# A change to a kernel

A Trainium2 kernel in raw Bass. Each change is traced through the code before it is run; then its result is given, and at the end why.

## The inputs

From the reference program:

~~~python
D_MODEL = 1024
BATCH = 1
SEQ = 256
DEPTH = 2
N_A_LAYERS = DEPTH // 2
N_B_LAYERS = DEPTH - N_A_LAYERS
SSM_EXPAND = 2
D_INNER = SSM_EXPAND * D_MODEL
SSM_HEAD_DIM = 64
SSM_HEADS = D_INNER // SSM_HEAD_DIM
SSM_GROUPS = 4
SSM_STATE = 128
CONV_WIDTH = 4
CHUNK = 256
CONV_DIM = D_INNER + 2 * SSM_GROUPS * SSM_STATE
SSM_IN_DIM = D_INNER + CONV_DIM + SSM_HEADS
MLA_HEADS = 16
QK_NOPE = 64
QK_ROPE = 32
V_HEAD = 64
Q_LORA = 384
KV_LORA = 256
ROPE_BASE = 10000.0
Q_BLOCK = 128
MLA_IN_DIM = Q_LORA + MLA_HEADS * V_HEAD
EPS = 1e-6
MIX_WIDTH = D_MODEL
ATT_WIDTH = MIX_WIDTH // 2
FOURIER_WIDTH = MIX_WIDTH - ATT_WIDTH
N_HEADS = 8
HEAD_DIM = ATT_WIDTH // (2 * N_HEADS)
V_HEAD_DIM = 2 * HEAD_DIM
N_FGROUPS = 4
FGROUP_DIM = FOURIER_WIDTH // N_FGROUPS
IN_COLS = 3 * ATT_WIDTH + FOURIER_WIDTH
D_FF = ((8 * D_MODEL + 3 * 256 - 1) // (3 * 256)) * 256
LN_EPS = 1e-5
SUBLN_EPS = 1e-5
ALPHA = (2.0 * DEPTH) ** 0.25
BETA = (8.0 * DEPTH) ** -0.25
LAMBDA_STD = 0.1
def setup_inputs(seed=0):
    out = dict(first_inputs(seed))
    for name, value in second_inputs(seed + 1).items():
        if name != "x":
            out[name + "_2"] = value
    return out
def setup_inputs(seed=0):
    import zlib
    import numpy as np
    out = dict(_drawn_inputs(seed))
    spreads = {}
    factors = {'g_pre': 4.7,
     'ssm_conv_b': 4.995,
     'ssm_g_out': 7.182,
     'kv_g_in': 8.0,
     'kv_g_latent': 8.0,
     'mla_g_q': 8.0,
     'g_final': 5.251,
     'ln_in_g_2': 5.166,
     'ln_in_b_2': 3.84,
     'lam_params_2': 2.725,
     'subln_g_2': 40.258,
     'b_f_2': 35.855,
     'ln1_g_2': 3.946,
     'ln1_b_2': 3.719,
     'ln2_g_2': 3.865,
     'ln2_b_2': 10.217}
    for name, (base, spread) in spreads.items():
        noise = np.random.default_rng([zlib.crc32(name.encode()), seed]).standard_normal(out[name].shape)
        drawn = base * np.exp(spread * noise) if base else spread * noise
        out[name] = __import__('jax').numpy.asarray(drawn.astype(out[name].dtype))
    for name, factor in factors.items():
        out[name] = (out[name] * factor).astype(out[name].dtype)
    return out
~~~

## The kernel

This version passes the check below. Parts that the changes do not touch are left out, as marked.

~~~python
import math
from contextlib import ExitStack
import numpy as np
import concourse.bass as bass
from concourse import mybir
F32 = mybir.dt.float32
F32R = mybir.dt.float32r
I32 = mybir.dt.int32
ACT = mybir.ActivationFunctionType
ALU = mybir.AluOpType
AX = mybir.AxisListType.X
P = 128
S = 256
T = S // P
D = 1024
KT = D // P
DEPTH = 2
D_INNER, SSM_HEADS, SSM_GROUPS, SSM_STATE, SSM_HD = 2048, 32, 4, 128, 64
CONV_DIM, CONV_W = D_INNER + 2 * SSM_GROUPS * SSM_STATE, 4
HPG = SSM_HEADS // SSM_GROUPS
GW = D_INNER // SSM_GROUPS
MH, NOPE, ROPE, VH = 16, 64, 32, 64
QKD = NOPE + ROPE
HR = ROPE // 2
Q_LORA, KV_LORA = 384, 256
EPS = 1e-6
NH, HD, VD = 8, 32, 64
ATT_W = 512
NG, GD = 4, 128
D_FF = 2816
# ... lines 31 to 34 left out
RAW, SPL = 3, 4
AHEAD = 3
DT_AT, CUM_AT, CB_AT = 1, 7, 9
FF_UNITS = D_FF // S
def lambda_init(layer):
    return 0.8 - 0.6 * math.exp(-0.3 * layer)
# ... lines 41 to 50 left out
    plan = [("bc", i) for i in range(4)] + [("xs", i) for i in range(8)]
# ... lines 52 to 78 left out
X_USES = score_bank_uses()
# ... lines 80 to 87 left out
NU = len(UNITS)
UNIT = {name: n for n, name in enumerate(UNITS)}
# ... lines 90 to 99 stand in the diff
    plan += [(("y", g, j), "v") for g in range(SSM_GROUPS) for j in range(2)]
    plan += [(("h1", t, b), "v") for t in range(T) for b in range(2)]
    plan += [(("ckv", 0), "v"), (("cq", 0), "v"), (("cq", 1), "v")]
    plan += [(("qk", 0), "a"), (("qk", 1), "a")]
    for h in range(MH):
# ... lines 105 to 108 left out
        plan += [(("pt", h), "v")]
    plan += [(("o", 3), "v")]
# ... lines 111 to 121 stand in the diff
    return plan
FILLS = fill_plan()
FILL = {name: n for n, (name, _) in enumerate(FILLS)}
def emptied(n):
    by = FILLS[n][1]
    return by, sum(1 for _, e in FILLS[:n + 1] if e == by)
TAB, TAB_W = {}, 0
for _name, _w in (("ident", P), ("tri", P), ("mask3", 3 * P), ("causal", 3 * P), ("dist", T * S),
                  ("cos_s", T * S), ("sin_s", T * S), ("cos_c", P), ("nsin_c", P), ("inv", HR),
                  ("q_scale", 4)):
    TAB[_name] = (TAB_W, TAB_W + _w)
# ... lines 133 to 144 stand in the diff
    with ExitStack() as ctx:
        def sb(name, shape, dt=F32):
            return ctx.enter_context(nc.sbuf_tensor(name, shape, dt))
        def sem(name):
            return ctx.enter_context(nc.semaphore(name))
# ... lines 150 to 152 left out
        ahi = sb("ahi", [P, KT, S], F32R)
        alo = sb("alo", [P, KT, S], F32R)
        bhi = sb("bhi", [P, KT, S], F32R)
        blo = sb("blo", [P, KT, S], F32R)
        res = sb("res", [P, T, D])
# ... lines 158 to 169 left out
        arena = sb("arena", [P, 13312])
        ps = ctx.enter_context(nc.psum_tensor("ps", [P, 8, 512], F32))
        G = [ps[:, i, :] for i in range(4)]
        X = [ps[:, 4 + i, :] for i in range(2)]
# ... lines 174 to 179 stand in the diff
            return vec[:, VEC[name][0] + i:VEC[name][0] + i + n]
        def rowv(name):
            return row[:, ROW[name][0]:ROW[name][1]]
        ident = const("ident")
        tri = const("tri")
        at = [0]
        def scal(n):
            at[0] += n
            assert at[0] <= 960
            return small[:, at[0] - n:at[0]]
# ... lines 190 to 204 left out
        oss = scal(2 * NH)
        ors = scal(2 * NH)
# ... lines 207 to 213 stand in the diff
        bct = arena[:, 9728:11776].rearrange("p (k c) -> p k c", k=8)
        mring = arena[:, 9728:9728 + MR * S].rearrange("p (r c) -> p r c", r=MR)
# ... lines 216 to 224 left out
        xn = arena[:, 0:2048].rearrange("p (t c) -> p t c", t=T)
# ... lines 226 to 237 left out
        ptr = arena[:, 12032:12800].rearrange("p (r c) -> p r c", r=2)
        rtmp = arena[:, 12800:13312]
# ... lines 240 to 254 stand in the diff
        ws_done, dt_t, narrow_out, krope_psum = (
            sem("ws_done"), sem("dt_t"), sem("narrow_out"), sem("krope_psum"))
        x_in = [sem(f"x_in{t}") for t in range(T)]
        ident_in, tab_in, vec_in, wf_in = sem("ident_in"), sem("tab_in"), sem("vec_in"), sem("wf_in")
        row_in, pos_in, wsm_in = sem("row_in"), sem("pos_in"), sem("wsm_in")
        w_loaded = [sem(f"w_loaded{i}") for i in range(RAW)]
        w_hi, w_lo_v, w_lo_p, w_used = sem("w_hi"), sem("w_lo_v"), sem("w_lo_p"), sem("w_used")
        par_in = [sem("par_in0"), sem("par_in1")]
        tp_full = sem("tp_full")
        tp_hi = sem("tp_hi")
        tp_v, tp_a = sem("tp_v"), sem("tp_a")
# ... lines 266 to 269 left out
        xn_done = sem("xn_done")
# ... lines 271 to 284 left out
        acc_psum, acc_read, lead_t0 = sem("acc_psum"), sem("acc_read"), sem("lead_t0")
# ... lines 286 to 290 left out
        q_rope, k_rope = sem("q_rope"), sem("k_rope")
        s_psum, s_max, p_done = sem("s_psum"), sem("s_max"), sem("p_done")
        o_psum, o_gated = sem("o_psum"), sem("o_gated")
        r_final = sem("r_final")
# ... lines 295 to 300 stand in the diff
        ln_mv, ln_rs, ln_done = sem("ln_mv"), sem("ln_rs"), sem("ln_done")
# ... lines 302 to 308 left out
            def until(self, name, ahead=AHEAD):
                while self.n < min(UNIT[name] + 1 + ahead, NU):
                    self.one(self.n)
                    self.n += 1
        def made(eng, name):
            eng.wait_ge(w_used, UNIT[name] + 1)
        def wait_emptied(eng, f):
            by, n = emptied(f)
            eng.wait_ge(tp_v if by == "v" else tp_a, n)
# ... lines 318 to 345 left out
        def _(pe):
# ... lines 347 to 404 left out
            def fill(name):
                f = FILL[name]
                if f >= 4:
                    wait_emptied(pe, f - 2)
                return bank_of(f)
            def turn_pair(name, src, c0, n=2):
                bank = fill(name)
                for k in range(n):
                    for t in range(T):
                        tr = pe.transpose(bank[:, k * S + t * P:k * S + (t + 1) * P],
                                          src[:, t, c0 + k * P:c0 + (k + 1) * P], ident)
                tr.then_inc(tp_full, 1)
# ... lines 417 to 425 left out
            def keep_busy(bank, n):
                for _ in range(n):
                    pe.matmul(bank, ones[:, :], ones[:, :].unsqueeze(1).to_broadcast([P, 4, P]),
                              start=True, stop=True)
            def narrow_turn(bank, c0):
                for t in range(T):
                    tr = pe.transpose(bank[:, c0 + t * 32:c0 + (t + 1) * 32],
                                      cumt[:, t * P:(t + 1) * P], ident[0:32, 0:32])
                return tr
# ... lines 435 to 443 stand in the diff
                bank = fill(("xs", i))
                for t in range(T):
                    for k in range(2):
                        tr = pe.transpose(bank[:, t * S + k * P:t * S + (k + 1) * P],
                                          xsf[:, i % 2, k, t * P:(t + 1) * P], ident)
                tr.then_inc(tp_full, 1)
            def group_products(g):
# ... lines 451 to 456 left out
                pe.matmul(X[g % 2][:, S:S + P], bct[:, g, P:S], bct[:, 4 + g, P:S], start=True,
                          stop=True, skip_group_check=True).then_inc(cb_psum, 1)
# ... lines 459 to 594 left out
            def half_products(name, t, b, ah, al, kts, bank, first, last):
                s_ = first_half_ready(name)
                c = slice(b * 512, (b + 1) * 512)
                for i, k in enumerate(kts):
                    rest_ready(name, (i + 1) * D)
                    wh = whi[:, s_, i * D:(i + 1) * D][:, c]
                    wl = wlo[:, s_, i * D:(i + 1) * D][:, c]
                    h_ = ah[:, k, t * P:(t + 1) * P]
                    l_ = al[:, k, t * P:(t + 1) * P]
                    pe.matmul(bank, h_, wh, start=first and i == 0, stop=False, skip_group_check=True)
                    pe.matmul(bank, h_, wl, start=False, stop=False, skip_group_check=True)
# ... lines 606 to 612 stand in the diff
                for t, b, n in order:
                    name, kts, ready = names[n]
                    if t == 0 and b == 0:
                        ready()
# ... lines 617 to 628 stand in the diff
                for n, (name, kts, ready) in enumerate(names[:whole]):
# ... lines 630 to 636 stand in the diff
                    bank = fill((*name, t, b))
                    for k in range(4):
                        c = (4 * b + k) * P
                        tr = pe.transpose(bank[:, k * P:(k + 1) * P], res[:, t, c:c + P], ident)
                    tr.then_inc(tp_full, 1)
            def y_ready(i):
                def ready():
                    wait_emptied(pe, FILL["y", i // 2, i % 2])
# ... lines 645 to 657 left out
            def turn_tile_when(name, t):
                n = 2 * name[1] + (0 if name[0] == "h" else 1)
# ... lines 660 to 666 stand in the diff
                                     i == 0, i == 1)
            for t in range(T):
                wait_emptied(pe, FILL["h1", t, 1])
                mm = tile_products(("ckv", 0), t, ahi, alo, range(KT), KT, KV_LORA, [G[t]], True, True)
# ... lines 671 to 674 left out
                else:
                    mm.then_inc(w_used, 1)
            narrow(X[0][0:32, 0:S], ahi, alo, slice(32, 64)).then_inc(ckv_psum, 1)
            cq_tile(0, 1).then_inc(w_used, 1)
            pe.wait_ge(narrow_out, 2)
            narrow_turn(X[1], 0).then_inc(krope_psum, 1)
# ... lines 681 to 835 left out
            o_half(3, 0, 1).then_inc(acc_psum, 1)
# ... lines 837 to 842 stand in the diff
                for t in range(T):
                    pe.wait_ge(acc_read, 4 * acc + 2 * (t + 1))
# ... lines 845 to 860 stand in the diff
                    if n < 32:
# ... lines 862 to 881 left out
                    for j, (a, b) in enumerate(steps):
                        mm = pe.matmul(o, a, b, start=(first and j == 0), stop=(last and j == 2),
                                       skip_group_check=True)
                    if done:
                        mm.then_inc(w_used, 1)
# ... lines 887 to 892 stand in the diff
                        pe.wait_ge(ds_max, 2 * NH * l + 2 * h)
                    for t in range(T):
                        for c in range(2):
                            n = 2 * h + c
                            rr = slice(n % 4 * HD, (n % 4 + 1) * HD)
                            mm = pe.matmul(X[c][:, t * S:(t + 1) * S],
                                           qkt[rr, n // 4, t * P:(t + 1) * P], qkt[rr, 4 + n // 4, :],
                                           start=True, stop=True, skip_group_check=True)
                            if t == T - 1:
# ... lines 902 to 928 stand in the diff
                    for k in range(T):
                        for t in range(T):
                            tr = pe.transpose(bank[:, k * S + t * P:k * S + (t + 1) * P],
                                              dar[:, h % 2, t, k * P:(k + 1) * P], ident)
                    tr.then_inc(tp_full, 1)
                def diff_pv(h):
                    wait_emptied(pe, FILL["dpt", l, h])
                    o = slice(h * VD, (h + 1) * VD)
                    for t in range(T):
                        for k in range(T):
                            mm = pe.matmul(G[2 + t][:, o],
                                           dpt[:, h % 2, k * S + t * P:k * S + (t + 1) * P],
                                           v2[:, k, o], start=(k == 0), stop=(k == T - 1),
                                           skip_group_check=True)
                    mm.then_inc(do_psum, 1)
# ... lines 944 to 947 left out
                for h in range(NH + 1):
# ... lines 949 to 958 left out
                    if h >= 1:
# ... lines 960 to 982 stand in the diff
                def gate_up(j):
                    for i in range(2):
                        if i == 0:
                            pe.wait_ge(gu_done, T * (FF_UNITS * l + max(j, 3) - (j == 2) * 2))
                        streamed(("gu", l, j, i), ahi, alo, range(4 * i, 4 * i + 4), 4, 512,
                                 [[X[0]], [X[1]]], i == 0, i == 1)
                def ff_turn(j):
                    pe.wait_ge(gu_done, T * (FF_UNITS * l + j + 1))
# ... lines 991 to 995 left out
                for j in range(2, FF_UNITS):
                    gate_up(j)
                    ff_turn(j - 1)
                    if j < FF_UNITS - 1:
                        if j == 2:
                            pe.wait_ge(acc_read, 4 * (3 + 2 * l))
                        name, kts = down(j - 2)
                        wait_emptied(pe, FILL["ff", l, j - 2])
                        streamed(name, bhi, blo, kts, 2, D, [[G[0], G[2]], [G[1], G[3]]], j == 2, False)
                def last_ready(d):
                    def ready():
                        wait_emptied(pe, FILL["ff", l, d])
                    return ready
                tail = [(*down(d), last_ready(d)) for d in range(FF_UNITS - 3, FF_UNITS)]
# ... lines 1010 to 1016 stand in the diff
            def link(ins):
                step[0] += 1
                ins.then_inc(act_step, 1)
                act.wait_ge(act_step, step[0])
            def split_one(u):
                act.wait_ge(w_loaded[u % RAW], 16 * (u // RAW + 1))
                if u >= SPL:
                    act.wait_ge(w_used, u - SPL + 1)
# ... lines 1025 to 1059 left out
            def halves_hi(name, dst, k0, gain=None, n=2, also=None):
                f = FILL[name]
                act.wait_ge(tp_full, f + 1)
                bank = bank_of(f)
                if gain is None:
                    ins = act.copy(dst[:, k0:k0 + n, :], bank[:, 0:n * S].rearrange("p (k c) -> p k c", k=n))
                else:
                    for d_, k_, g_, i_ in [(dst, k0, *gain)] + (also or []):
                        for k in range(n):
                            ins = act.activation(d_[:, k_ + k, :], bank[:, k * S:(k + 1) * S],
                                                 ACT.Identity, scale=vcol(g_, i_ + k))
                ins.then_inc(tp_hi, 1)
# ... lines 1072 to 1274 left out
            for h in range(MH):
# ... lines 1276 to 1292 left out
                if h == 7:
                    act.wait_ge(half_done, T)
                    for t in range(T):
                        part_ready(("gate", 3), t, 6)
                        act.activation(gb[:, t, 512:1024], G[2 + t], ACT.Tanh, scale=half_scale[:, t:t + 1]
                                       ).then_inc(gate_tanh, 1)
# ... lines 1299 to 1304 stand in the diff
            split.until(("vu", 0, 0), 0)
            squares(N_F, lambda t: res[:, t, :], D, lambda t: act.wait_ge(acc_read, 4 + 2 * (t + 1)),
                    lambda t: first_hi() if t == 0 else None)
            dscale = HD ** -0.5
            for l in range(DEPTH):
                if l:
                    split.until(("vu", l, 0), 0)
                    tile_hi(("h", l), 0)
# ... lines 1313 to 1326 stand in the diff
                    if i < 2:
                        for j in range(2):
                            ins = act.activation(qkt[:, 2 * i + j, :], bank[:, j * S:(j + 1) * S], ACT.Identity,
                                                 scale=const("q_scale")[:, 2 * i + j:2 * i + j + 1])
# ... lines 1331 to 1337 left out
                def probs(n):
                    act.wait_ge(ds_max, 2 * NH * l + n + 1)
                    m = nmax[:, 2 * (n % 2):2 * (n % 2) + 2]
                    h, c = n // 2, n % 2
                    for t in range(T):
                        s_ = (h * 2 + c) * T + t
                        ins = act.activation(dpr[:, h % 2, c, t, :], dsr[:, n % 2, t, :], ACT.Exp,
                                             bias=m[:, t:t + 1], scale=-1.0,
# ... lines 1346 to 1360 stand in the diff
                    if h >= 2:
                        act.wait_ge(do_psum, NH * l + h - 1)
                    act.copy(dpt[:, h % 2, :], TP[f % 2]).then_inc(tp_a, 1)
                probs(0)
                probs(1)
                for h in range(NH + 1):
                    if h + 1 < NH:
                        if h >= 1:
                            act.wait_ge(da_done, NH * l + h)
# ... lines 1370 to 1380 left out
                    if h == 5:
                        made(act, ("vu", l, 3))
                        for t in range(T):
# ... lines 1384 to 1399 stand in the diff
                    stage_split(("gu", l, j, 1))
                    made(act, ("gu", l, j, 1))
                    if j >= 2:
                        act.wait_ge(gu_done, T * (FF_UNITS * l + j - 1))
# ... lines 1404 to 1413 left out
        def _(dve):
            step = [0]
            def link(ins):
                step[0] += 1
                ins.then_inc(dve_step, 1)
                dve.wait_ge(dve_step, step[0])
# ... lines 1420 to 1442 left out
            def halves_lo(name, hi, lo, k0, gain=None, n=2, also=None):
                f = FILL[name]
                dve.wait_ge(tp_hi, HI_COUNT[f])
                bank = bank_of(f)
                if gain is None:
                    ins = dve.tensor_tensor(lo[:, k0:k0 + n, :],
                                            bank[:, 0:n * S].rearrange("p (k c) -> p k c", k=n),
                                            hi[:, k0:k0 + n, :].bitcast(F32), ALU.subtract)
                else:
                    for h_, l_, k_, g_, i_ in [(hi, lo, k0, *gain)] + (also or []):
                        for k in range(n):
                            ins = dve.scalar_tensor_tensor(
                                l_[:, k_ + k, :], bank[:, k * S:(k + 1) * S], vcol(g_, i_ + k),
                                h_[:, k_ + k, :].bitcast(F32), ALU.mult, ALU.subtract)
                ins.then_inc(tp_v, 1)
# ... lines 1458 to 1495 left out
            def trig_second():
# ... lines 1497 to 1501 left out
                for l in range(DEPTH):
# ... lines 1503 to 1510 stand in the diff
                for t in range(T):
# ... lines 1512 to 1590 left out
            def mixw(h):
                dve.wait_ge(e_done, h + 1)
                m = mring[:, h % MR, :].rearrange("p (t c) -> p t c", t=T)
                c = cbm[:, h // HPG, :].rearrange("p (b c) -> p b c", b=3)[:, 0:3:2, :]
                dve.tensor_tensor(m, m, c, ALU.mult).then_inc(m_done, 1)
# ... lines 1596 to 1606 left out
            def y_out(g):
                dve.wait_ge(y_head, (g + 1) * HPG)
                b = ((G[2], G[3]), (TP[0], TP[1]))[g % 2]
# ... lines 1610 to 1619 stand in the diff
                    y_out(p // 4 - 1)
# ... lines 1621 to 1660 left out
            def add_half(n, t, b, name, scale, dst):
                if (t, b) == (1, 1):
                    made(dve, name)
# ... lines 1664 to 1670 stand in the diff
                    f = FILL[(*name, t, b)]
                    dve.wait_ge(tp_hi, HI_COUNT[f])
                    a = (slice(None), slice(4 * b, 4 * b + 4), slice(t * P, (t + 1) * P))
                    dve.tensor_tensor(alo[a], TP[f % 2].rearrange("p (k c) -> p k c", k=4),
                                      ahi[a].bitcast(F32), ALU.subtract).then_inc(tp_v, 1)
# ... lines 1676 to 1855 left out
            centre(0, 0)
# ... lines 1857 to 1868 stand in the diff
                dve.wait_ge(lead_t0, 2 * l + 1)
                dve.tensor_copy(v2[:, 0, :], G[2]).then_inc(v_done, 1)
                split.until(("qk", l, 2), 0)
                made(dve, ("vu", l, 1))
                dve.tensor_copy(v2[:, 1, :], G[3]).then_inc(v_done, 1)
                for i in QK_ORDER[:2]:
                    split.until(("qk", l, i))
                def scores_max(n):
                    dve.wait_ge(ds_psum, 2 * NH * l + n + 1)
                    if n >= 2:
                        dve.wait_ge(dp_done, 2 * NH * l + n - 1)
# ... lines 1880 to 1885 left out
                    ins.then_inc(ds_max, 1)
                def combine(h):
                    dve.wait_ge(dp_done, 2 * NH * l + 2 * h + 2)
                    if h >= 2:
                        dve.wait_ge(tp_full, FILL["dpt", l, h - 2] + 1)
# ... lines 1891 to 1894 left out
                    for t in range(T):
                        ins = dve.scalar_tensor_tensor(dar[:, h % 2, t, :], dpr[:, h % 2, 1, t, :],
                                                       cf[:, t:t + 1], dpr[:, h % 2, 0, t, :],
# ... lines 1898 to 1908 stand in the diff
                    if h + 1 < NH:
# ... lines 1910 to 1915 left out
                    if h < NH:
# ... lines 1917 to 1922 stand in the diff
                    link(dve.tensor_tensor(
                        o_, G[2 + t].rearrange("p (h w) -> p h w", w=VD),
                        drc.rearrange("p (h c t) -> p h c t", c=2, t=T)[:, :, 0, t].unsqueeze(2).to_broadcast([P, NH, VD]), ALU.mult))
# ... lines 1926 to 1943 stand in the diff
                norm_half(acc, 0, 0, out_unit)
# ... lines 1945 to 1949 left out
                tile_lo(("hm", l), 0)
# ... lines 1951 to 1956 left out
                tile_lo(("hm", l), 1)
# ... lines 1958 to 1981 left out
                if more:
# ... lines 1983 to 1994 stand in the diff
                    norm_half(acc, 1, 1, out_unit)
# ... lines 1996 to 1999 left out
        def _(pool):
            step = [0]
            def link(ins):
                step[0] += 1
                ins.then_inc(pool_step, 1)
                pool.wait_ge(pool_step, step[0])
# ... lines 2006 to 2091 left out
HI_COUNT, _n = {}, 0
for _f, (_name, _by) in enumerate(FILLS):
    if _by == "v" and _name[0] != "pt":
        _n += 1
    HI_COUNT[_f] = _n
# ... lines 2097 to 2120 left out
def kernel(**inputs):
# ... lines 2122 to 2131 left out
        kind, i = name[0], name[-1]
        if kind in ("bc", "xs"):
# ... lines 2134 to 2164 left out
    def features(v):
        return v.reshape(-1, P).T
    cw = g["ssm_conv_w"][0].reshape(CONV_W, 24, P).transpose(2, 1, 0).reshape(P, -1)
# ... lines 2168 to 2177 stand in the diff
    wf = g["w_f_2"].transpose(2, 0, 1, 3)
    params = np.stack([g["g_final"], g["ln_in_g_2"], g["ln_in_b_2"]]
# ... lines 2180 to 2197 left out
~~~

## The check

Each version is built for the chip and then run in the instruction-level simulator with its race detector on. The run must end, and the outputs must be finite and agree with the reference within bounds. A version can fail by a data race, a semaphore race, a deadlock, NaN or inf, wrong values, a read of memory that it has not written, or a refusal by the build. The simulator fills memory that was never written with NaN and refuses most reads of bytes that still belong to an earlier tile.

## Change 1, to the kernel above

~~~diff
--- before.py
+++ after.py
@@ -90,10 +90,14 @@
 D_SPLITS = {0: ("qk", 1), 1: ("qk", 3), 2: ("vu", 2), 4: ("vu", 3), 6: ("w_o", 2)}
 def side_pieces(h):
     return (0, 12, 22, 32, 36, 40, 44)[h + 2] if h < 5 else 48
+F_ORDER = [("pq", 0), ("pq", 1), ("fy", 0), ("pq", 2), ("fy", 1), ("pq", 3), ("fy", 2), ("fy", 3)]
+F_END = {6: 2, 7: 4, 8: 6, 9: 7, 10: 8}
 def fourier_steps(h):
-    return {6: [("pq", 0), ("f", 0)], 7: [("pq", 1), ("fy", 0), ("f", 1)],
-            8: [("pq", 2), ("fy", 1), ("f", 2)],
-            9: [("pq", 3), ("fy", 2), ("f", 3), ("fy", 3)]}.get(h, [])
+    return F_ORDER[F_END.get(h - 1, 0):F_END[h]] if h in F_END else []
+def fourier_count(kind, g):
+    return F_ORDER.index((kind, g)) + 1
+def copied_count(g):
+    return sum(1 for k_, _ in F_ORDER[:fourier_count("pq", g)] if k_ == "pq")
 def fill_plan():
     plan = [(("x", j), "v") for j in range(4)]
     plan += [(("xs", i), "a") for i in range(8)]
@@ -111,11 +115,8 @@
     for l in range(DEPTH):
         plan += [(("h", l, t, b), "v") for t in range(T) for b in range(2)]
         for h in range(NH + 1):
-            for kind, g in fourier_steps(h):
-                plan += [((kind, l, g), "v" if kind == "fy" else "a")]
             if h >= 1:
                 plan += [(("dpt", l, h - 1), "a")]
-        plan += [((kind, l, g), "v" if kind == "fy" else "a") for kind, g in fourier_steps(NH + 1)]
         plan += [(("do", l, j), "v") for j in range(2)]
         plan += [(("hm", l, t, b), "v") for t in range(T) for b in range(2)]
         plan += [(("ff", l, j), "v") for j in range(FF_UNITS)]
@@ -133,12 +134,12 @@
     TAB_W += _w
 VEC, VEC_W = {}, 0
 for _name, _w in (("conv_w", 24 * CONV_W), ("conv_b", 24), ("g_pre0", KT), ("g_pre1", KT),
-                  ("g_out", 16), ("kv_g", KT), ("g_lat", 2), ("g_q", 3), ("b_f", DEPTH * 4)):
+                  ("g_out", 16), ("kv_g", KT), ("g_lat", 2), ("g_q", 3), ("b_f", DEPTH * 4),
+                  ("subln", DEPTH * 2)):
     VEC[_name] = (VEC_W, VEC_W + _w)
     VEC_W += _w
 ROW, ROW_W = {}, 0
-for _name, _w in (("a_log", 32), ("dt_bias", 32), ("d_skip", 32), ("lam", DEPTH * 4 * HD),
-                  ("subln", DEPTH * VD)):
+for _name, _w in (("a_log", 32), ("dt_bias", 32), ("d_skip", 32), ("lam", DEPTH * 4 * HD)):
     ROW[_name] = (ROW_W, ROW_W + _w)
     ROW_W += _w
 def build(nc, x, wstream, tables, vecs, rows, pos, wsmall, wf, params, out):
@@ -174,6 +175,9 @@
         TP = [ps[:, 6 + i, :] for i in range(2)]
         def bank_of(f):
             return (TP + X)[f] if f < 4 else TP[f % 2]
+        FB = [G[0], G[1], X[0], X[1]]
+        def acc_bank(n, t, b):
+            return X[t] if n in (2, 4) and b == 1 else G[2 * b + t]
         def const(name):
             return tab[:, TAB[name][0]:TAB[name][1]]
         def vcol(name, i, n=1):
@@ -207,7 +211,6 @@
         bst = scal(24)
         mv = scal(4)
         half_scale = scal(T)
-        subg = scal(DEPTH * VD)
         zb = arena[:, 0:4096].rearrange("p (t c) -> p t c", t=T)
         xsb = arena[:, 4096:8192].rearrange("p (t c) -> p t c", t=T)
         cbm = arena[:, 8192:9728].rearrange("p (g c) -> p g c", g=SSM_GROUPS)
@@ -240,15 +243,15 @@
         qkt = arena[:, 0:2048].rearrange("p (k c) -> p k c", k=8)
         v2 = arena[:, 2048:3072].rearrange("p (t c) -> p t c", t=T)
         u2 = arena[:, 3072:4096].rearrange("p (t c) -> p t c", t=T)
-        pqr = arena[:, 4096:4608]
-        ftr = arena[:, 4608:4864]
+        cw = arena[:, 4096:5120].rearrange("p (q k) -> p q k", q=2)
+        pqr = arena[:, 11776:12800].rearrange("p (r k) -> p r k", r=2)
         dpr = arena[:, 5120:7168].rearrange("p (r c t k) -> p r c t k", r=2, c=2, t=T)
         dar = arena[:, 7168:8192].rearrange("p (r t k) -> p r t k", r=2, t=T)
         dpt = arena[:, 8192:9216].rearrange("p (r k) -> p r k", r=2)
         dsr = arena[:, 9216:10240].rearrange("p (r t k) -> p r t k", r=2, t=T)
         od = arena[:, 10240:11264].rearrange("p (t c) -> p t c", t=T)
         osq = arena[:, 11264:11776]
-        wfs = arena[:, 12800:13312].rearrange("p (g c) -> p g c", g=NG)
+        wfs = arena[:, 12800:13312]
         sgr = arena[:, 0:1024].rearrange("p (r t c) -> p r t c", r=2, t=T)
         hfr = arena[:, 1024:2048].rearrange("p (r t c) -> p r t c", r=2, t=T)
         xsum = arena[:, 2048:4096].rearrange("p (t c) -> p t c", t=T)
@@ -295,6 +298,8 @@
         qk_done, v_done, u_done = (sem("qk_done"), sem("v_done"), sem("u_done"))
         ds_psum, ds_max, dp_done, da_done = sem("ds_psum"), sem("ds_max"), sem("dp_done"), sem("da_done")
         do_psum, do_ss, do_rs, do_done = sem("do_psum"), sem("do_ss"), sem("do_rs"), sem("do_done")
+        f_full, f_copied, fy_hi, fy_lo = sem("f_full"), sem("f_copied"), sem("fy_hi"), sem("fy_lo")
+        f_fold, cw_done = sem("f_fold"), sem("cw_done")
         lam_exp = sem("lam_exp")
         lam_pre = sem("lam_pre")
         lam_done = sem("lam_done")
@@ -435,9 +440,15 @@
             pe.wait_ge(const_set, 1)
             keep_busy(G[3], 7)
             pe.wait_ge(ident_in, 16)
-            pe.wait_ge(xn_done, T)
-            for j in range(4):
-                turn_pair(("x", j), xn, 2 * j * P)
+            for t in range(T):
+                pe.wait_ge(xn_done, t + 1)
+                for j in range(4):
+                    bank = bank_of(FILL["x", j])
+                    for k in range(2):
+                        tr = pe.transpose(bank[:, k * S + t * P:k * S + (t + 1) * P],
+                                          xn[:, t, (2 * j + k) * P:(2 * j + k + 1) * P], ident)
+                    if t == T - 1:
+                        tr.then_inc(tp_full, 1)
             keep_busy(G[3], 3)
             def xs_turn(i):
                 pe.wait_ge(conv_act, 2 * (4 + i) + 2)
@@ -606,7 +617,7 @@
                     mm = pe.matmul(bank, l_, wh, start=False, stop=last and i == len(kts) - 1,
                                    skip_group_check=True)
                 return mm
-            def acc_tail(names, n0, ah_of, between):
+            def acc_tail(stage, names, n0, ah_of, between):
                 last = len(names) - 1
                 order = [(0, b, n) for b in range(2) for n in range(n0, last)] + [(0, 0, last), (0, 1, last)]
                 order += [(1, b, n) for b in range(2) for n in range(n0, last + 1)]
@@ -617,12 +628,12 @@
                     if (t, b, n) in between:
                         between[t, b, n]()
                     ah, al = ah_of(n)
-                    mm = half_products(name, t, b, ah, al, kts, G[2 * b + t], n == 0, n == last)
+                    mm = half_products(name, t, b, ah, al, kts, acc_bank(stage, t, b), n == 0, n == last)
                     if t == 1 and b == 1:
                         mm.then_inc(w_used, 1)
                     elif n == last:
                         mm.then_inc(acc_psum, 1)
-            def acc_units(names, ah_of, first_wait, skew, between):
+            def acc_units(stage, names, ah_of, first_wait, skew, between):
                 first_wait()
                 whole = len(names) - skew
                 banks = [[G[0], G[2]], [G[1], G[3]]]
@@ -630,7 +641,7 @@
                     ready()
                     ah, al = ah_of(n)
                     streamed(name, ah, al, kts, 2, D, banks, n == 0, False)
-                acc_tail(names, whole, ah_of, between)
+                acc_tail(stage, names, whole, ah_of, between)
             def turn_tile(name, t, half_ready):
                 for b in range(2):
                     half_ready(b)
@@ -660,7 +671,7 @@
                 turn_tile(name, t, lambda b: pe.wait_ge(ln_done, 2 * T * n + 2 * t + b + 1))
             def h1_turn(t):
                 turn_tile(("h1",), t, lambda b: pe.wait_ge(acc_read, 2 * t + b + 1))
-            acc_units(y_units, lambda n: (bhi, blo) if n < 4 else (ahi, alo), banks_free, 2,
+            acc_units(0, y_units, lambda n: (bhi, blo) if n < 4 else (ahi, alo), banks_free, 2,
                       {(1, 1, 6): lambda: h1_turn(0)})
             def cq_tile(i, t):
                 return tile_products(("cq", i), t, ahi, alo, range(4 * i, 4 * i + 4), 4, Q_LORA, [G[2 + t]],
@@ -837,6 +848,7 @@
             o_half(3, 1, 0).then_inc(acc_psum, 1)
             o_half(1, 1, 1)
             o_half(2, 1, 1)
+            keep_busy(X[0], 2)
             turn_tile_when(("h", 0), 0)
             o_half(3, 1, 1)
             def lead_units(names, fills, banks, acc):
@@ -845,16 +857,27 @@
                     for i, name in enumerate(names):
                         if i < 2:
                             wait_emptied(pe, FILL[(*fills, t, i)])
-                        if t == 0 and i == (3 if len(names) == 4 else 1):
+                        if t == 0 and i == 3:
                             turn_tile_when(fills, 1)
                         mm = tile_products(name, t, ahi, alo, range(4 * (i % 2), 4 * (i % 2) + 4), 4, 512,
                                            [banks[i // 2][t]], i % 2 == 0, i % 2 == 1)
                         if t == T - 1:
                             mm.then_inc(w_used, 1)
-                    if t == 0:
-                        mm.then_inc(lead_t0, 1)
             for l in range(DEPTH):
-                lead_units([("vu", l, 0), ("vu", l, 1)], ("h", l), [[G[2], G[3]]], 1 + 2 * l)
+                def v_products(i, t):
+                    wait_emptied(pe, FILL["h", l, t, i])
+                    return tile_products(("vu", l, i), t, ahi, alo, range(4 * i, 4 * i + 4), 4, 512, [G[2 + t]],
+                                         i == 0, i == 1)
+                pe.wait_ge(acc_read, 4 * (1 + 2 * l) + 2)
+                v_products(0, 0)
+                keep_busy(X[0], 2)
+                turn_tile_when(("h", l), 1)
+                pe.wait_ge(wf_in, 16 * (l + 1))
+                for q, name in enumerate(("cos_c", "nsin_c")):
+                    pe.matmul(X[q], const(name), wfs, start=True, stop=True).then_inc(f_fold, 1)
+                v_products(0, 1).then_inc(w_used, 1)
+                v_products(1, 0).then_inc(lead_t0, 1)
+                v_products(1, 1).then_inc(w_used, 1)
                 turned(("qk", l, 0), ahi, alo, G[0])
                 turned(("qk", l, 2), ahi, alo, G[1])
                 def side_piece(n):
@@ -887,6 +910,7 @@
                 def diff_scores(h):
                     if h == 0:
                         pe.wait_ge(qk_done, 4 * l + 2)
+                        pe.wait_ge(cw_done, 2 * l + 2)
                     if h == NH // 2:
                         pe.wait_ge(qk_done, 4 * l + 4)
                     if h >= 1:
@@ -902,27 +926,25 @@
                                 mm.then_inc(ds_psum, 1)
                 def fourier(kind, g):
                     cs, ss = (const(n_).rearrange("p (k c) -> p k c", k=T) for n_ in ("cos_s", "sin_s"))
-                    bank = fill((kind, l, g))
+                    bank = FB[g]
                     if kind == "pq":
-                        pe.wait_ge(u_done, T * (l + 1))
+                        if g == 0:
+                            pe.wait_ge(u_done, T * (l + 1))
+                        if g == 2:
+                            pe.wait_ge(ds_max, 2 * NH * (l + 1))
                         for q, m in enumerate((cs, ss)):
                             for k in range(T):
                                 mm = pe.matmul(bank[:, q * S:(q + 1) * S],
                                                u2[:, k, g * GD:(g + 1) * GD], m[:, k, :],
                                                start=(k == 0), stop=(k == T - 1),
                                                skip_group_check=True)
-                    elif kind == "f":
-                        wait_emptied(pe, FILL["pq", l, g])
-                        pe.matmul(bank[:, 0:S], const("cos_c"), pqr[:, 0:S], start=True, stop=False,
-                                  skip_group_check=True)
-                        mm = pe.matmul(bank[:, 0:S], const("nsin_c"), pqr[:, S:2 * S], start=False,
-                                       stop=True, skip_group_check=True)
                     else:
-                        pe.wait_ge(wf_in, 16 * (l + 1))
-                        wait_emptied(pe, FILL["f", l, g])
-                        mm = pe.matmul(bank[:, 0:S], wfs[:, g, :], ftr, start=True, stop=True,
-                                       skip_group_check=True)
-                    mm.then_inc(tp_full, 1)
+                        pe.wait_ge(f_copied, NG * l + copied_count(g))
+                        for q in range(2):
+                            mm = pe.matmul(bank[:, 0:S], cw[:, q, g * GD:(g + 1) * GD],
+                                           pqr[:, g % 2, q * S:(q + 1) * S], start=(q == 0), stop=(q == 1),
+                                           skip_group_check=True)
+                    mm.then_inc(f_full, 1)
                 def diff_pt(h):
                     pe.wait_ge(da_done, NH * l + h + 1)
                     bank = fill(("dpt", l, h))
@@ -960,23 +982,34 @@
                         diff_pt(h - 1)
                     if h >= 2:
                         diff_pv(h - 2)
-                diff_pv(NH - 1)
+                def w_o_half(i, t, b):
+                    pe.wait_ge(fy_lo, NG * l + (2 if i == 2 and b == 0 else 4))
+                    mm = half_products(("w_o", l, i), t, b, bhi, blo, (2 * i, 2 * i + 1),
+                                       acc_bank(2 + 2 * l, t, b), i == 2, False)
+                    if (t, b) == (1, 1):
+                        mm.then_inc(w_used, 1)
                 for kind, g in fourier_steps(NH + 1):
                     fourier(kind, g)
-                def o_banks():
-                    pe.wait_ge(u_done, T * (l + 1))
-                    pe.wait_ge(do_ss, T * (l + 1))
+                w_o_half(2, 0, 0)
+                for kind, g in fourier_steps(NH + 2):
+                    fourier(kind, g)
+                diff_pv(NH - 1)
+                w_o_half(2, 1, 0)
+                for t in range(T):
+                    w_o_half(2, t, 1)
+                for b in range(2):
+                    for t in range(T):
+                        w_o_half(3, t, b)
                 def o_ready(i):
                     def ready():
-                        if i == 3:
+                        if i == 0:
                             pe.wait_ge(do_done, T * (l + 1))
                             for j in range(2):
                                 turn_pair(("do", l, j), od, 2 * j * P)
-                        wait_emptied(pe, FILL["fy", l, 2 * i - 3] if i >= 2 else FILL["do", l, i])
+                        wait_emptied(pe, FILL["do", l, i])
                     return ready
-                acc_units([(("w_o", l, i), (2 * i, 2 * i + 1), o_ready(i)) for i in (2, 3, 0, 1)],
-                          lambda n: (bhi, blo), o_banks, 2,
-                          {(1, 1, 3): lambda: turn_tile_when(("hm", l), 0)})
+                acc_tail(2 + 2 * l, [None] * 2 + [(("w_o", l, i), (2 * i, 2 * i + 1), o_ready(i)) for i in range(2)], 2,
+                         lambda n: (bhi, blo), {(1, 1, 3): lambda: turn_tile_when(("hm", l), 0)})
                 pe.wait_ge(ds_max, 2 * NH * (l + 1))
                 lead_units([("gu", l, j, i) for j in range(2) for i in range(2)], ("hm", l),
                            [[X[0], X[1]], [G[0], G[1]]], 2 + 2 * l)
@@ -1010,7 +1043,7 @@
                 between = {(0, 1, FF_UNITS - 3): lambda: ff_turn(FF_UNITS - 1)}
                 if l + 1 < DEPTH:
                     between[1, 1, FF_UNITS - 3] = lambda: turn_tile_when(("h", l + 1), 0)
-                acc_tail([None] * (FF_UNITS - 3) + tail, FF_UNITS - 3, lambda n: (bhi, blo), between)
+                acc_tail(3 + 2 * l, [None] * (FF_UNITS - 3) + tail, FF_UNITS - 3, lambda n: (bhi, blo), between)
         @block.scalar
         def _(act):
             step = [0]
@@ -1299,6 +1332,10 @@
                 if h in A_SPLITS:
                     split.until(A_SPLITS[h], 0)
             halves_hi(("o", 3), ahi, 6)
+            def load_wf(l):
+                act.dma_start(wfs, wf[:, l, :, :].rearrange("p g c -> p (g c)")).then_inc(wf_in, 16)
+            act.wait_ge(q_rope, 3 * T)
+            load_wf(0)
             def first_hi():
                 split.until(("vu", 0, 1), 0)
                 tile_hi(("h", 0), 0)
@@ -1313,14 +1350,14 @@
                     split.until(("vu", l, 1), 0)
                 split.until(("qk", l, 0), 0)
                 tile_hi(("h", l), 1)
+                for q in range(2):
+                    act.wait_ge(f_fold, 2 * l + q + 1)
+                    act.copy(cw[:, q, :], X[q]).then_inc(cw_done, 1)
                 if l == 0:
                     load_par(2)
                     load_par(3)
-                    act.wait_ge(q_rope, 3 * T)
                 else:
                     load_par(5)
-                    act.wait_ge(tp_full, FILL["fy", l - 1, NG - 1] + 1)
-                act.dma_start(wfs, wf[:, l, :, :]).then_inc(wf_in, 16)
                 def qk_out(i):
                     made(act, ("qk", l, i))
                     bank = G[QK_ORDER.index(i) % 2]
@@ -1346,15 +1383,14 @@
                                              accum_out=dsum[:, s_:s_ + 1])
                     ins.then_inc(dp_done, 1)
                 def fourier_out(kind, g):
-                    f = FILL[kind, l, g]
-                    act.wait_ge(tp_full, f + 1)
+                    act.wait_ge(f_full, 2 * NG * l + fourier_count(kind, g))
                     if kind == "pq":
-                        act.copy(pqr, TP[f % 2]).then_inc(tp_a, 1)
-                    elif kind == "f":
-                        act.copy(ftr, TP[f % 2][:, 0:S]).then_inc(tp_a, 1)
+                        if g >= 2:
+                            act.wait_ge(f_full, 2 * NG * l + fourier_count("fy", g - 2))
+                        act.copy(pqr[:, g % 2, :], FB[g]).then_inc(f_copied, 1)
                     else:
-                        act.activation(bhi[:, 4 + g, :], TP[f % 2][:, 0:S], ACT.Identity,
-                                       bias=vcol("b_f", 4 * l + g)).then_inc(tp_hi, 1)
+                        act.activation(bhi[:, 4 + g, :], FB[g][:, 0:S], ACT.Identity,
+                                       bias=vcol("b_f", 4 * l + g)).then_inc(fy_hi, 1)
                 def diff_pt_out(h):
                     f = FILL["dpt", l, h]
                     act.wait_ge(tp_full, f + 1)
@@ -1384,16 +1420,19 @@
                             act.copy(u2[:, t, :], G[t]).then_inc(u_done, 1)
                     if h in D_SPLITS:
                         split.until((D_SPLITS[h][0], l, D_SPLITS[h][1]))
-                for kind, g in fourier_steps(NH + 1):
-                    fourier_out(kind, g)
+                for h in (NH + 1, NH + 2):
+                    for kind, g in fourier_steps(h):
+                        fourier_out(kind, g)
+                split.until(("gu", l, 0, 0), 0)
                 for j in range(2):
-                    halves_hi(("do", l, j), bhi, 2 * j)
+                    halves_hi(("do", l, j), bhi, 2 * j, ("subln", 2 * l))
                 split.until(("gu", l, 0, 1), 0)
                 tile_hi(("hm", l), 0)
                 split.until(("gu", l, 1, 1), 0)
                 tile_hi(("hm", l), 1)
                 if l == 0:
                     load_par(4)
+                    load_wf(1)
                 def stage_split(name):
                     split.until(name, min(AHEAD, UNIT["down", l, FF_UNITS - 1] - UNIT[name]))
                 for j in range(FF_UNITS):
@@ -1503,8 +1542,8 @@
                     link(dve.tensor_scalar(lamv[:, 8 + l:9 + l], lamv[:, 5 + 2 * l:6 + 2 * l],
                                            lamv[:, 4 + 2 * l:5 + 2 * l], -lambda_init(l),
                                            ALU.subtract, ALU.add))
-                    dve.tensor_scalar(subg[:, l * VD:(l + 1) * VD], rowv("subln")[:, l * VD:(l + 1) * VD],
-                                      1.0 - lambda_init(l), None, ALU.mult)
+                    dve.tensor_scalar(vcol("subln", 2 * l, 2), vcol("subln", 2 * l, 2), 1.0 - lambda_init(l),
+                                      None, ALU.mult)
             def dt_first():
                 dve.wait_ge(row_in, 16)
                 dve.wait_ge(dt_psum, 1)
@@ -1610,10 +1649,13 @@
                 for t in range(T):
                     dve.tensor_tensor(xsb[:, t, g * GW:(g + 1) * GW], b[t], dxr[:, g % 2, t, :], ALU.add
                                       ).then_inc(y_raw, 1)
+            for h in range(4):
+                mixw(h)
             split.until(("z", 1))
             for p in range(PAIRS):
-                mixw(2 * p)
-                mixw(2 * p + 1)
+                if p >= 2:
+                    mixw(2 * p)
+                    mixw(2 * p + 1)
                 if p % 4 == INTER_AT + 1:
                     carry(p // 4)
                 if p % 4 == 0 and p >= 4:
@@ -1664,7 +1706,7 @@
                 else:
                     dve.wait_ge(acc_psum, 3 * n + 2 * t + b + 1)
                 c = slice(b * 512, (b + 1) * 512)
-                dve.scalar_tensor_tensor(dst[:, t, c], res[:, t, c], scale, G[2 * b + t], ALU.mult, ALU.add
+                dve.scalar_tensor_tensor(dst[:, t, c], res[:, t, c], scale, acc_bank(n, t, b), ALU.mult, ALU.add
                                          ).then_inc(acc_read, 1)
             def tile_lo(name, t):
                 for b in range(2):
@@ -1857,12 +1899,12 @@
             stretch(0, 0)
             gained_half(1, 0)
             tile_lo(("h", 0), 0)
-            split.until(("vu", 0, 1), 0)
             gained_half(1, 1)
             first_variance(1)
             centre(0, 1)
             stretch(0, 1)
             tile_lo(("h", 0), 1)
+            split.until(("vu", 0, 1), 0)
             dscale = HD ** -0.5
             for l in range(DEPTH):
                 split.until(("qk", l, 0), 0)
@@ -1898,11 +1940,10 @@
                                                        ALU.mult, ALU.add)
                     ins.then_inc(da_done, 1)
                 def fourier_lo(g):
-                    f = FILL["fy", l, g]
-                    dve.wait_ge(tp_hi, HI_COUNT[f])
-                    dve.scalar_tensor_tensor(blo[:, 4 + g, :], TP[f % 2][:, 0:S],
-                                             vcol("b_f", 4 * l + g), bhi[:, 4 + g, :].bitcast(F32),
-                                             ALU.add, ALU.subtract).then_inc(tp_v, 1)
+                    dve.wait_ge(fy_hi, NG * l + g + 1)
+                    dve.scalar_tensor_tensor(blo[:, 4 + g, :], FB[g][:, 0:S], vcol("b_f", 4 * l + g),
+                                             bhi[:, 4 + g, :].bitcast(F32), ALU.add, ALU.subtract
+                                             ).then_inc(fy_lo, 1)
                 scores_max(0)
                 scores_max(1)
                 for h in range(NH + 1):
@@ -1917,6 +1958,8 @@
                         combine(h)
                     if h - 1 in D_SPLITS:
                         split.until((D_SPLITS[h - 1][0], l, D_SPLITS[h - 1][1]))
+                for g in (2, 3):
+                    fourier_lo(g)
                 for t in range(T):
                     dve.wait_ge(do_psum, NH * (l + 1))
                     o_ = od[:, t, :].rearrange("p (h w) -> p h w", w=VD)
@@ -1926,18 +1969,16 @@
                     link(dve.tensor_tensor(osq, od[:, t, :], od[:, t, :], ALU.mult))
                     dve.tensor_reduce(oss[:, NH * t:NH * t + NH], osq.rearrange("p (h w) -> p h w", w=VD),
                                       AX, ALU.add).then_inc(do_ss, 1)
-                    fourier_lo(2 + t)
-                for t in range(T):
+                for t in range(T):
+                    if t == 1:
+                        split.until(("gu", l, 0, 0), 0)
                     o_ = od[:, t, :].rearrange("p (h w) -> p h w", w=VD)
-                    sg = subg[:, l * VD:(l + 1) * VD].unsqueeze(1).to_broadcast([P, NH, VD])
                     dve.wait_ge(do_rs, T * l + t + 1)
-                    link(dve.tensor_tensor(
+                    dve.tensor_tensor(
                         o_, o_, ors[:, NH * t:NH * t + NH].unsqueeze(2).to_broadcast([P, NH, VD]),
-                        ALU.mult))
-                    dve.tensor_tensor(o_, o_, sg, ALU.mult).then_inc(do_done, 1)
+                        ALU.mult).then_inc(do_done, 1)
                 for j in range(2):
-                    halves_lo(("do", l, j), bhi, blo, 2 * j)
-                split.until(("w_o", l, 1), 0)
+                    halves_lo(("do", l, j), bhi, blo, 2 * j, ("subln", 2 * l))
                 split.until(("gu", l, 0, 1), 0)
                 n, acc, out_unit = 1 + 2 * l, 2 + 2 * l, ("w_o", l, 1)
                 params_ready(n + 1)
@@ -1983,12 +2024,12 @@
                     stretch(n, 0)
                     norm_half(acc, 1, 0, out_unit)
                     tile_lo(("h", l + 1), 0)
-                    split.until(("vu", l + 1, 1), 0)
                     norm_half(acc, 1, 1, out_unit)
                     variance(n, 1, LN_EPS)
                     centre(n, 1)
                     stretch(n, 1)
                     tile_lo(("h", l + 1), 1)
+                    split.until(("vu", l + 1, 1), 0)
                 else:
                     stretch(n, 0)
                     norm_half(acc, 1, 0, out_unit)
@@ -2168,10 +2209,11 @@
     vecs = np.concatenate(
         [cw, features(g["ssm_conv_b"][0]), features(g["g_pre"][0]), features(g["g_pre"][1]),
          features(g["ssm_g_out"][0]), features(g["kv_g_in"]), features(g["kv_g_latent"]),
-         features(g["mla_g_q"][0]), features(g["b_f_2"].reshape(-1))], 1)
+         features(g["mla_g_q"][0]), features(g["b_f_2"].reshape(-1)),
+         features(np.tile(g["subln_g_2"], (1, 4)).reshape(-1))], 1)
     rows = np.concatenate(
         [g["ssm_A_log"].reshape(-1), g["ssm_dt_bias"].reshape(-1), g["ssm_D"].reshape(-1),
-         g["lam_params_2"].reshape(-1), g["subln_g_2"].reshape(-1)])[None]
+         g["lam_params_2"].reshape(-1)])[None]
     wsmall = np.concatenate(
         [tiles(w_in, 0, 8, D_INNER + CONV_DIM, 32).reshape(P, 8, 32),
          tiles(g["kv_w_down"], 0, 8, KV_LORA, 32).reshape(P, 8, 32)], 2)
~~~

### Trace

1. Hunks in order.
- Plan: Fourier steps become `F_ORDER`/`F_END`, with `fourier_count` and `copied_count`; the Fourier entries leave `fill_plan`.
- Tables: `subln` moves from `ROW` (and `subg`) to `VEC`, four columns.
- Banks: `FB = [G[0], G[1], X[0], X[1]]`; `acc_bank` puts w_o column half 1 into `X[t]`.
- Arena: `cw` 4096:5120, `pqr` 11776:12800 in two slots, `wfs` flat at 12800:13312; `ftr` goes.
- Semaphores: `f_full, f_copied, fy_hi, fy_lo, f_fold, cw_done` are added.
- PE: x transposes run per tile; `acc_tail` takes a stage; a `keep_busy(X[0], 2)` is added; `lead_units` loses its `lead_t0` increment; `v_products` and two fold matmuls are added; `fourier`, w_o and the `do` turn are reordered.
- Act: `load_wf`, `cw` copies, `fourier_out`, and gained `do` halves.
- DVE: `subln` scaled in place, four `mixw` hoisted, accumulator reads through `acc_bank`, Fourier lows, subln multiply removed, splits moved.
- Host: vecs and rows repacked.

2. Fourier counts by hand. `fourier_steps(6)` is `F_ORDER[0:2]` = pq0, pq1; 7 gives fy0, pq2; 8 gives fy1, pq3; 9 gives fy2; 10 gives fy3. That is eight `f_full` increments per layer, and Act waits `2 * NG * l + fourier_count`, with 2·NG = 8. `copied_count(0)` = 1, (1) = 2, (2) = 3, (3) = 4, matching one `f_copied` per pq. The bases agree in both layers.

3. Is a `pqr` slot overwritten too soon? For g = 2, slot 0, Act waits `fourier_count("fy", 0)` = 3, so the reader of slot 0 has finished. For g = 3, slot 1, it waits 5, which is fy1. In layer 1, g = 0 follows layer 0's fy2 wait on the same Act queue. The slots are protected.

4. Does the algebra of the fold hold? The old result is wf.T(cos_c.T p + nsin_c.T q). The new stationary operand is `cw[:, q]` = const.T @ wfs, so the product is wf.T const p. The two agree for a symmetric DFT table. That const is symmetric is what its cosine and sine names imply; the table's construction is left out.

5. Who orders `wfs`, `cw` and the X banks? `load_wf(0)` follows `act.wait_ge(q_rope, 3 * T)`, the wait that preceded this DMA before, for rtmp at the same address. PE waits `wf_in` 16·(l+1). `load_wf(1)` follows Act's `f_fold` wait of 2 in layer 0, so the layer 0 reads are complete. Act copies X[0] and X[1] after `f_fold`; PE waits `cw_done` 2l+2 in `diff_scores(0)` before writing X again. In layer 1 the fold follows `ff_turn(FF_UNITS - 1)`, which waits `gu_done` for every unit. The fold is ordered.

6. Does w_o overwrite banks still being read? `w_o_half(2, 0, 0)` writes G[0] after `fy_lo` ≥ NG·l+2. DVE raises `fy_lo` only after `fy_hi`, so both readers have left G[0] and G[1]. The X halves wait for NG·l+4. Units 2 and 3 use k-tiles 4 to 7, exactly the fy outputs. The removed `o_banks` waits covered `u_done` and `do_ss`: `u_done` now stands at pq0, before G[0] is written, and G[2], G[3] are no longer w_o banks. The next writes of G[2], G[3] are in `down`, after `acc_read` ≥ 4·(3+2l). No hole appears there.

7. Gate/up lead banks. Tile 0 uses X[0] and G[0] after `acc_read` ≥ 4·acc+2, which covers `acc_bank(2, 0, 0)` = G[0] and `acc_bank(2, 0, 1)` = X[0]. Tile 1 uses X[1] and G[1] after +4. The bank change and the reader agree.

8. subln. Tiled to 4·64 per layer, it gives two identical 128-row columns per layer. `halves_hi` with `("subln", 2 * l)` reads columns 2l and 2l+1 for k = 0, 1, which are right for all four k-tiles. Whether DVE has waited on `vec_in` before the in-place scale lies in left-out lines.

9. Smaller places. The x transposes raise `tp_full` once per j, at the second tile, so the count stays four. The four hoisted `mixw` keep their order 0 to 3; MR and the feeders of `e_done` are left out, so their effect is not decided. `row` loses more columns than `vec` gains.

10. The removed increment: who counted on `lead_t0`? Before, `lead_units` held `if t == 0: mm.then_inc(lead_t0, 1)` and ran twice per layer, for vu and for gu. Layer 0 vu brought the count to 1, gu to 2, and layer 1 vu to 3. The DVE wait is `dve.wait_ge(lead_t0, 2 * l + 1)`: 1 in layer 0, 3 in layer 1. That matches exactly.

11. After the change, `lead_units` increments nothing, and the only printed increment is `v_products(1, 0).then_inc(lead_t0, 1)`, once per layer. Layer 0 gives 1, and the wait of 1 passes. In layer 1 the count reaches 2 and DVE waits for 3.

12. Could the wait have been edited? The hunk beginning at old line 1857 ends at `split.until(("qk", l, 0), 0)`; the wait comes straight after it and lies in no hunk, so it stays `2 * l + 1`. Could the gu call still supply the missing count? Its new body keeps only `if t == T - 1: mm.then_inc(w_used, 1)`. A further increment in a left-out line is not indicated, since the old count of two per layer meets the formula exactly.

13. Consequence in layer 1: DVE stops before copying G[2] into `v2`, so `v_done` stays short, and the later `split.until(("qk", 1, 2), 0)` and `scores_max` never run. PE's `turned(("qk", l, 2), ahi, alo, G[1])` needs that unit, which DVE splits only behind the blocked wait, so PE stalls, and Act too. No engine behind that point can add to `lead_t0`: PE's last contribution is already made. The wait is unsatisfiable on any schedule.

14. Weighing: the new Fourier path, fold and bank sharing close on their own waits. The undecided places are the `vec_in` wait and the `mixw` hoist. The `lead_t0` shortfall is certain in layer 1, whatever the schedule. The forecast is a hang, with DVE waiting for `lead_t0` = 3 while it stays at 2.

Verdict before the run: it deadlocks (chance of passing: 4 in 100).

### Result

The version deadlocked.

~~~text
DeadlockException: Deadlock detected!
simulate(): machine quiescent with 60 timeline(s) still parked — deadlock:
  core 0 I-4584: parked on SemWait { wait: SyncWait { sync_type: semaphore, id: 117, ant_name: Some("w_lo_v"), wait_mode: sem_ge_imm, wait_value: Some(93), wait_reg: None }, receive_overhead_ns: 29 }
  core 0 I-4603: parked on DeviceAc
~~~

## Trying a fix

Steps 10 to 13 found it: DVE waits for `lead_t0` of 3, which stays at 2. The waiter on `w_lo_v` 93 is likely PE at `("qk", 1, 2)`, split by DVE only afterwards; the message is cut. Restoring the gate/up increment also keeps the old numbering for any unprinted waiter.

~~~diff
--- before.py
+++ after.py
@@ -864,4 +864,6 @@
                         if t == T - 1:
                             mm.then_inc(w_used, 1)
+                    if t == 0:
+                        mm.then_inc(lead_t0, 1)
             for l in range(DEPTH):
                 def v_products(i, t):
~~~

The value products raise `lead_t0` to 1, layer 0's gate/up lead to 2 and layer 1's value products to 3, so the waits for 1 and 3 each release after G[2] is complete. All increments are on PE in that order. The restored one sits on a matmul with no other increment. What remains is a fault hidden in layer 1, such as an arena range reused by `cw` or `wfs`, or wrong values; the printed waits show none. Chance of passing: 85 in 100.

The patched version passed the check.

The pass confirms that the shortfall of `lead_t0` was what stopped the version; the patched version was not run on a chip. The patch cures the fault and adds no wait. It gives up one part of the change, the removal of the gate/up increment, whose layer 1 result no printed wait uses. Lowering the DVE threshold to `l + 1` would also fit the printed counts. The unit tied to the `w_lo_v` wait rests on left-out lines and stays a guess.

## Why change 1 failed

The deciding rule is counting in the code: a threshold above the count that the semaphore can still reach is never met. The engines synchronise only through semaphores, so a chip would hang too (not run), a case that the Trainium skill's hang page lists as an unsatisfiable semaphore wait. Before the change, the lines were protected because the shared helper counted twice per layer, the stride that the wait's formula assumes.

The trace in hindsight. Steps 10 to 13 decided it, and they hold. The message shows a wait further downstream, which fits step 13's halted splits.

Step 1 undercounts in its list: it names one added `keep_busy(X[0], 2)`, but the diff adds two.

Step 4's symmetry of the table, step 8's `vec_in` wait and step 9's `mixw` hoist rested on left-out lines. The patched version passed with all of them in place, so the simulator found no fault there, nor in the Fourier, fold and bank paths of steps 2 to 7. That is a result for the whole version, not a separate test of each part, and not one for a chip.

To carry over. When a semaphore increment is removed from a helper that several callers share, recount every increment per loop trip, and check each wait's threshold on every trip, since the first can still match.
